# A change to a kernel

A Trainium2 kernel in raw Bass. Each change is traced through the code before it is run; then its result is given, and at the end why.

## The inputs

From the reference program:

~~~python
D_MODEL = 1024
BATCH = 1
SEQ = 256
DEPTH = 2
N_MIXERS = 2
WINDOWS = (128, 512, 2048)
DILATIONS = (1, 4, 16)
N_GROUPS = len(WINDOWS)
N_HEADS = 16
HEAD_DIM = D_MODEL // N_HEADS
ROPE_THETA = 10000.0
POOL_SIZES = (2, 4, 8, 16)
N_POOL_GROUPS = len(POOL_SIZES)
POOL_CH = D_MODEL // N_POOL_GROUPS
D_FF = ((8 * D_MODEL // 3 + 255) // 256) * 256
N_EXPERTS = 8
TOP_K = 2
D_FF_EXPERT = 7 * D_MODEL // 2
MOE_BLOCK = 256
RMS_EPS = 1e-6
MASK_VALUE = -1e30
kernel_name = 'hybrid_dilated_attn_pool_moe_trunk'
_drawn_inputs = setup_inputs
def setup_inputs(seed: int = 0) -> dict:
    key = jax.random.key(seed)
    ks = jax.random.split(key, 16)
    n_even = (DEPTH + 1) // 2
    n_odd = DEPTH // 2
    f32 = jnp.float32
    def nrm(k, shape, fan_in):
        return jax.random.normal(k, shape, f32) * (fan_in ** -0.5)
    def gain(k, shape):
        return 1.0 + 0.1 * jax.random.normal(k, shape, f32)
    return {
        'x': jax.random.normal(ks[0], (BATCH, SEQ, D_MODEL), f32),
        'mix_norm': gain(ks[1], (DEPTH, D_MODEL)),
        'ffn_norm': gain(ks[2], (DEPTH, D_MODEL)),
        'attn_w_qkv': nrm(ks[3], (n_even, D_MODEL, N_GROUPS * 3 * D_MODEL), D_MODEL),
        'attn_w_o': nrm(ks[4], (n_even, D_MODEL, D_MODEL), D_MODEL),
        'pool_w': nrm(ks[5], (n_odd, N_POOL_GROUPS, POOL_CH, POOL_CH), POOL_CH),
        'pool_scale': gain(ks[6], (n_odd, D_MODEL)),
        'dense_w_gate': nrm(ks[7], (n_even, D_MODEL, D_FF), D_MODEL),
        'dense_w_up': nrm(ks[8], (n_even, D_MODEL, D_FF), D_MODEL),
        'dense_w_down': nrm(ks[9], (n_even, D_FF, D_MODEL), D_FF),
        'moe_router': nrm(ks[10], (n_odd, D_MODEL, N_EXPERTS), D_MODEL),
        'moe_w_gate': nrm(ks[11], (n_odd, N_EXPERTS, D_MODEL, D_FF_EXPERT), D_MODEL),
        'moe_w_up': nrm(ks[12], (n_odd, N_EXPERTS, D_MODEL, D_FF_EXPERT), D_MODEL),
        'moe_w_down': nrm(ks[13], (n_odd, N_EXPERTS, D_FF_EXPERT, D_MODEL), D_FF_EXPERT),
        'final_norm': gain(ks[14], (D_MODEL,)),
    }
def setup_inputs(seed=0):
    import zlib
    import numpy as np
    out = dict(_drawn_inputs(seed))
    spreads = {}
    factors = {}
    for name, (base, spread) in spreads.items():
        noise = np.random.default_rng([zlib.crc32(name.encode()), seed]).standard_normal(out[name].shape)
        drawn = base * np.exp(spread * noise) if base else spread * noise
        out[name] = __import__('jax').numpy.asarray(drawn.astype(out[name].dtype))
    for name, factor in factors.items():
        out[name] = (out[name] * factor).astype(out[name].dtype)
    return out
~~~

## The kernel

This version passes the check below. Parts that the changes do not touch are left out, as marked.

~~~python
from contextlib import ExitStack
import concourse.bass as bass
from concourse import mybir
ALU = mybir.AluOpType
ACT = mybir.ActivationFunctionType
AX = mybir.AxisListType
F32 = mybir.dt.float32
F32R = mybir.dt.float32r
I32 = mybir.dt.int32
U32 = mybir.dt.uint32
P = 128
SEQ = 256
TT = SEQ // P
D = 1024
KD = D // P
# ... lines 16 to 23 left out
N_FB = D_FF // FB
E = 8
D_FFE = 3584
EB = 512
N_EB = D_FFE // EB
POOL_SIZES = (2, 4, 8, 16)
PG = len(POOL_SIZES)
# ... lines 31 to 34 left out
UNIT = 2048
RAW = 4
RING = 11
SPLIT = 3
N_QKV = QUARTERS * GROUPS * 3
U_WO = N_QKV
U_DENSE = U_WO + QUARTERS
U_POOL = U_DENSE + 3 * N_FB
U_MOE = U_POOL + 1
UE = 6 * N_EB
# ... lines 45 to 86 left out
ORDER += [("turn out", 0), ("scores", 12), ("piece", 0), ("piece", 1), ("turn out", 1), ("piece", 2),
          ("split", U_WO + 2), ("turn", 12), ("scores", 13), ("piece", 3), ("turn out", 2),
          ("values", 12), ("piece", 4), ("split", U_WO + 3), ("turn", 13), ("scores", 14), ("piece", 5),
          ("values", 13), ("piece", 6), ("turn", 14), ("scores", 15), ("piece", 7), ("values", 14), ("piece", 8),
          ("turn", 15), ("piece", 9), ("values", 15), ("piece", 10), ("turn out", 3), ("piece", 11),
# ... lines 92 to 101 stand in the diff
    with ctx:
        def sb(name, shape, dt=F32, scope=ctx):
            return scope.enter_context(nc.sbuf_tensor(name, shape, dt))
        def sem(name):
            return ctx.enter_context(nc.semaphore(name))
        raw = sb("raw", [P, RAW, UNIT])
        w_hi = sb("w_hi", [P, SPLIT, UNIT], F32R)
        w_lo = sb("w_lo", [P, SPLIT, UNIT], F32R)
        a_hi = sb("a_hi", [P, KD * SEQ], F32R)
        a_lo = sb("a_lo", [P, KD * SEQ], F32R)
        x = sb("x", [P, TT, D])
        twin = ExitStack()
        hn = sb("hn", [P, TT, D], F32, twin)
        twin.close()
        hn_hi = sb("hn_hi", [P, TT, D], F32R)
        rows = sb("rows", [P, 3, D])
        gain_col = sb("gain_col", [P, 4, KD])
        ident = sb("ident", [P, P])
        iota = sb("iota", [P, SEQ])
        upto = sb("upto", [P, TT, SEQ], F32R)
# ... lines 122 to 126 left out
        slot1 = sb("slot1", [P, TT, E])
        sel_r = sb("sel_r", [P, TT, E], F32R)
# ... lines 129 to 158 left out
        poolmat = sb("poolmat", [P, PG, TT, SEQ], F32R, early)
        hT = sb("hT", [P, KD, SEQ], F32, early)
        early.close()
        raw_late = sb("raw_late", [P, 3, UNIT])
# ... lines 163 to 169 stand in the diff
        h = sb("h", [P, EB])
        hT_hi = sb("hT_hi", [P, 4, P], F32R)
        hT_lo = sb("hT_lo", [P, 4, P], F32R)
        pick = sb("pick", [P, TT, P], F32R)
        place = sb("place", [P, SEQ], F32R)
        picked = rows[:, 0, :]
        token_f32 = sb("token_f32", [P, TT, 2])
        slot_info = sb("slot_info", [P, TT, E, 4], F32R)
        row_of = sb("row_of", [P, 1], U32)
# ... lines 179 to 184 stand in the diff
            if b < N_EB - 1:
                return hT_hi, hT_lo
# ... lines 187 to 191 left out
        ps = [ctx.enter_context(nc.psum_tensor(f"bank{n}", [P, 512], F32)) for n in range(8)]
# ... lines 193 to 200 left out
        hi_ready, lo_ready, unit_used = sem("hi_ready"), sem("lo_ready"), sem("unit_used")
        ss_ready, var_ready, std_ready = sem("ss_ready"), sem("var_ready"), sem("std_ready")
        ss1_ready = sem("ss1_ready")
        rstd_ready, hn_ready = sem("rstd_ready"), sem("hn_ready")
# ... lines 205 to 209 left out
        bias_ready, exp_ready = sem("bias_ready"), sem("exp_ready")
        eT_tr, eT_ready, pv_ready = sem("eT_tr"), sem("eT_ready"), sem("pv_ready")
# ... lines 212 to 225 stand in the diff
        overs_summed, routed, tie_ready = sem("overs_summed"), sem("routed"), sem("tie_ready")
        pick_ready, gather_ready = sem("pick_ready"), sem("gather_ready")
        xg_hi_ready, xg_lo_ready = sem("xg_hi_ready"), sem("xg_lo_ready")
        silu_ready, h_ready, htr_ready = sem("silu_ready"), sem("h_ready"), sem("htr_ready")
        hT_hi_ready, hT_lo_ready = sem("hT_hi_ready"), sem("hT_lo_ready")
        place_tr, place_ready = sem("place_tr"), sem("place_ready")
        y_hi_ready, y_lo_ready = sem("y_hi_ready"), sem("y_lo_ready")
        y_scaled, kept_ready, scattered, x_back = sem("y_scaled"), sem("kept_ready"), sem("scattered"), sem("x_back")
        info_hi_ready, scatter_done = sem("info_hi_ready"), sem("scatter_done")
# ... lines 235 to 237 left out
        scatter_ready, x_added, out_stored = sem("scatter_ready"), sem("x_added"), sem("out_stored")
# ... lines 239 to 248 left out
        def home(u, i=0):
            if u < U_MOE:
                return raw[:, u % RAW, :], raw_landed[u % RAW], 16 * (u // RAW + 1)
            e, j = divmod(u - U_MOE, UE)
            before, uses = ring_uses(j)
            slot = EXPERT_SLOT[j]
            return ring[slot], ring_landed[slot], 16 * (before + 1 + uses * e) + 16 * uses * i
        def split_hi(act, u, i=0):
            where, landed, value = home(u, i)
            act.wait_ge(landed, value)
            if u >= SPLIT:
                act.wait_ge(unit_used, u + 1 - SPLIT + UE * i)
            nc.scalar.activation(w_hi[:, u % SPLIT, :], where, ACT.Copy).then_inc(hi_ready, 1)
        def split_lo(dve, u, i=0):
            dve.wait_ge(hi_ready, u + 1 + UE * i)
            nc.vector.tensor_tensor(w_lo[:, u % SPLIT, :], home(u, i)[0],
                                    w_hi[:, u % SPLIT, :].bitcast(F32), ALU.subtract).then_inc(lo_ready, 1)
# ... lines 266 to 288 left out
        def gathers_before(g):
            return 0 if isinstance(g, int) and g == 0 else g - E + 1
        def placed_before(i):
            return i - E + 1
        def rstd(m, t):
            return stat[:, m, 6 + t:7 + t]
# ... lines 295 to 304 left out
        def _(sp):
# ... lines 306 to 311 left out
            for n, landed in ((0, unit0_landed), (1, raw_landed[0])):
                half = slice(n * UNIT // 2, (n + 1) * UNIT // 2)
                sp.dma_start(raw[:, 0, half], units[0][:, half]).then_inc(landed, 16)
            sp.dma_start(x[:, :, :], x_in.rearrange("(t p) d -> p t d", p=P)).then_inc(x_landed, 16)
            sp.dma_start(ident[:, :], ident_in).then_inc(ident_landed, 16)
            for dst, src in ((cos[:, :], cos_in), (sin[:, :], sin_in)):
                sp.dma_start(dst, src).then_inc(tables_landed, 16)
            load(unit_source(1), home(1))
            load(unit_source(2), home(2))
            sp.dma_start(mask[:, :, :], mask_in.rearrange("t p d -> p t d")).then_inc(mask_landed, 16)
            load(unit_source(3), home(3))
# ... lines 323 to 329 stand in the diff
                if u == 2 * RAW:
                    sp.wait_ge(tie_ready, MEMSETS)
                    for table in (hn_rows, sums):
                        for n in range(2):
                            sp.dma_start(table[EMPTY:EMPTY + P, n * EB:(n + 1) * EB], sg[:, :]).then_inc(empty_stored, 16)
                sp.wait_ge(lo_ready, u - RAW + 1)
                load(unit_source(u), home(u))
            sp.wait_ge(o_ready, N_STEP)
# ... lines 338 to 344 stand in the diff
                elif j >= RING:
                    sp.wait_ge(lo_ready, U_MOE + slot_before(j) + 1)
                elif j >= 3:
                    sp.wait_ge(lo_ready, U_MOE - RAW + j - 3 + 1)
                if j == RING - 1:
                    sp.wait_ge(hn_ready, TT)
                    sp.dma_start(hn_rows[0:SEQ, :].rearrange("(t p) d -> p t d", p=P), hn[:, :, :]).then_inc(rows_stored, 16)
                    sp.wait_ge(pool_added, PG * TT)
                    sp.dma_start(sums[0:SEQ, :].rearrange("(t p) d -> p t d", p=P), x[:, :, :]).then_inc(rows_stored, 16)
# ... lines 354 to 363 left out
            sp.wait_ge(routed, 1)
            more = sp.value_load(over_i[0:1, 0:1], min_val=0, max_val=1)
            def store_output():
                for t, ready in ((0, hn_ready), (1, out_ready)):
                    for n in range(2):
                        cols = slice(n * 512, (n + 1) * 512)
                        sp.wait_ge(ready, (TT if t == 0 else 0) + n + 1)
                        sp.dma_start(out[t * P:(t + 1) * P, cols], hn[:, t, cols]).then_inc(out_stored, 16)
                sp.wait_ge(out_stored, 16 * 2 * TT)
# ... lines 373 to 378 stand in the diff
        @block.gpsimd
        def _(pool):
# ... lines 381 to 387 left out
            for n in range(N_QKV * 2 // 3):
                pool.wait_ge(rope_read, n + 1)
                c, g, part = n // (2 * GROUPS), n // 2 % GROUPS, n % 2
                if c >= 2:
                    pool.wait_ge(scores_ready, 4 * (c - 1))
# ... lines 393 to 398 stand in the diff
            pool.dma_start(inv_count[:, :, :], inv_count_in.rearrange("(t p) g -> p t g", p=P)).then_inc(late_landed, 16)
            pool.dma_start(router_sb[:, :, :], router[0].rearrange("(k p) e -> p k e", p=P)).then_inc(late_landed, 16)
# ... lines 401 to 414 left out
        def _(act):
# ... lines 416 to 423 left out
            def split_turned(m, k):
                src = ps[4 + k // 2][:, k % 2 * SEQ:(k % 2 + 1) * SEQ]
# ... lines 426 to 543 left out
            for k in range(KD):
                act.wait_ge(tr_ready, 4 + k + 1)
                nc.scalar.activation(a_hi[:, k * SEQ:(k + 1) * SEQ], window_bank(k), ACT.Copy,
                                     scale=gain_col[:, 2, k:k + 1]).then_inc(a_hi_ready, 1)
            split_hi(act, U_MOE + 1)
            def turned_x(j):
                act.wait_ge(tr_ready, 12 + j + 1)
                nc.scalar.activation(hT[:, 2 * j:2 * j + 2, :], ps[4 + j][:, :].rearrange("p (k t) -> p k t", k=2),
                                     ACT.Copy).then_inc(hT_ready, 1)
            act.wait_ge(pool_added, 2 * TT)
            square(3, 0, 0, 0)
# ... lines 555 to 584 stand in the diff
                for j, (kind, b, half) in enumerate(MOE_SEQ):
                    if kind == "up" and half == 0:
                        act.wait_ge(unit_used, at + j)
                        act.wait_ge(h_ready, START + i * N_EB + b)
                        nc.scalar.activation(sg[:, :], ps[2 + b % 2][:, :], ACT.Silu).then_inc(silu_ready, 1)
                    if half == 1 and (kind == "gate" and b or kind == "down" and b == N_EB - 2):
                        d = b - 1 if kind == "gate" else b + 1
                        act.wait_ge(htr_ready, START + i * N_EB + d + 1)
# ... lines 593 to 605 left out
                for n in range(2):
# ... lines 607 to 612 left out
                    if by_rows and not last:
# ... lines 614 to 616 left out
                        nc.scalar.activation(y_rows[:, n * 512:(n + 1) * 512], ps[n][:, :], ACT.Copy,
                                             scale=slot_gate[:, 0:1]).then_inc(y_scaled, 1)
# ... lines 619 to 621 left out
                if not last and not by_rows:
                    gather(i + 1)
                    split_hi(act, U_MOE + UE + 2, i)
            def round_of_experts(first):
# ... lines 626 to 631 stand in the diff
                with act.Fori(0, E - 1) as e:
                    expert(e + first, False, first == 0)
# ... lines 634 to 640 left out
            def finish(first):
# ... lines 642 to 648 left out
                act.wait_ge(rstd_ready, 6)
                for n in range(2):
                    cols = slice(n * 512, (n + 1) * 512)
                    act.wait_ge(weighted_ready, n + 1)
                    nc.scalar.activation(hn[:, 1, cols], hn[:, 1, cols], ACT.Copy, scale=rstd(4, 1)).then_inc(out_ready, 1)
            more = round_of_experts(0)
# ... lines 655 to 660 stand in the diff
                round_of_experts(E)
                finish(E)
        @block.vector
        def _(dve):
# ... lines 665 to 669 left out
            def mean(m):
                dve.wait_ge(ss1_ready, m + 1)
                dve.wait_ge(ss_ready, m + 1)
                nc.vector.tensor_scalar(stat[:, m, 2:2 + TT], stat[:, m, 0:TT], 1.0 / D, EPS, ALU.mult, ALU.add)\
                    .then_inc(var_ready, 1)
            def invert(m):
# ... lines 676 to 685 stand in the diff
                        dve.wait_ge(a_hi_ready, before_these + k + 2)
                    cols = slice(k * SEQ, (k + 1) * SEQ)
                    nc.vector.scalar_tensor_tensor(a_lo[:, cols], ps[4 + k // 2][:, k % 2 * SEQ:(k % 2 + 1) * SEQ],
                                                   gain_col[:, m, k:k + 1], a_hi[:, cols].bitcast(F32),
                                                   ALU.mult, ALU.subtract).then_inc(a_lo_ready, 1)
            def split_all(m, before_these):
                split_turned(m, before_these, range(KD))
            def output_halves(c):
                dve.wait_ge(a_hi_ready, KD + c + 1)
# ... lines 695 to 733 left out
            for kind, n in ORDER:
# ... lines 735 to 737 left out
                if kind == "unit":
                    if not is_v(n):
# ... lines 740 to 745 left out
                        bank = ps[n % 2][:, :].rearrange("p (a t) -> p a t", a=2)
# ... lines 747 to 758 left out
                elif kind == "scores":
# ... lines 760 to 763 left out
                    for side in range(2):
# ... lines 765 to 768 left out
                        nc.vector.tensor_tensor_reduce(out=s_sb[:, side, :], in0=ps[3 + side][:, :], in1=mask[:, t, :],
                                                       scale=1.0, scalar=-3e38, op0=ALU.add, op1=ALU.max,
# ... lines 771 to 802 left out
            for s, (kind, b) in enumerate(DENSE_SEQ):
# ... lines 804 to 817 left out
                if (kind == "second" and b) or s == len(DENSE_SEQ) - 2:
# ... lines 819 to 821 left out
                    nc.vector.tensor_tensor(h_lo[:, :, :], dense_bank(d, 0).rearrange("p (k t) -> p k t", k=2),
                                            h_hi[:, :, :].bitcast(F32), ALU.subtract).then_inc(dlo_ready, 1)
                if s > 1 and U_DENSE + s + 2 < U_POOL:
                    split_lo(dve, U_DENSE + s + 2)
                for g in {5: (0,), 4: (1,), 3: (2, 3)}.get(len(DENSE_SEQ) - s, ()):
                    where, landed, value = home(U_POOL)
                    dve.wait_ge(landed, value)
                    dve.wait_ge(consts_landed, CONSTS)
                    part = where[:, g * 512:(g + 1) * 512].rearrange("p (k n) -> p k n", k=2)
                    scale = rows[:, 0, g * 256:(g + 1) * 256].unsqueeze(1).to_broadcast([P, 2, D // PG])
# ... lines 832 to 839 stand in the diff
                    dve.wait_ge(down_ready, 2 * t + n + 1)
                else:
                    dve.wait_ge(unit_used, U_POOL)
                cols = x[:, t, n * 512:(n + 1) * 512]
                nc.vector.tensor_tensor(cols, cols, ps[2 * t + n][:, :], ALU.add).then_inc(ffn_added, 1)
# ... lines 845 to 858 left out
            def turned_lo(k):
                dve.wait_ge(a_hi_ready, 2 * KD + QUARTERS + k + 1)
                cols = slice(k * SEQ, (k + 1) * SEQ)
                nc.vector.scalar_tensor_tensor(a_lo[:, cols], window_bank(k), gain_col[:, 2, k:k + 1], a_hi[:, cols].bitcast(F32),
                                               ALU.mult, ALU.subtract).then_inc(a_lo_ready, 1)
            def add_pooled(g, t):
                if (g, t) == (PG - 1, TT - 1):
                    dve.wait_ge(unit_used, U_POOL + 1)
                else:
                    dve.wait_ge(pooled, 2 * g + t + 1)
# ... lines 869 to 874 stand in the diff
            invert_tile(0)
# ... lines 876 to 889 left out
            turned_lo(6)
# ... lines 891 to 907 stand in the diff
                instruction.then_inc(route_step, 1)
                dve.wait_ge(route_step, steps[0])
            def normed_lo(t, n):
                cols = slice(n * 512, (n + 1) * 512)
                at = slice(t * D + n * 512, t * D + (n + 1) * 512)
                dve.wait_ge(hnsplit_hi, t + 1)
                nc.vector.tensor_tensor(a_lo[:, at], hn[:, t, cols], a_hi[:, at].bitcast(F32), ALU.subtract)\
# ... lines 915 to 921 stand in the diff
            chain(nc.vector.tensor_tensor(rank3[:, 1], rank3[:, 0], bar[:, :, :].unsqueeze(1).to_broadcast([P, TT, E, E]),
                                          ALU.is_gt))
            chain(nc.vector.tensor_reduce(rank, rank3[:, 1], AX.X, ALU.add))
            nc.vector.tensor_scalar(sel_r[:, :, :], rank, 2.0, None, ALU.is_lt).then_inc(sel_ready, 1)
# ... lines 926 to 935 stand in the diff
                chain(nc.vector.tensor_tensor(wt, ex, sel_r[:, :, :].bitcast(F32), ALU.mult))
                chain(nc.vector.tensor_reduce(rstat[:, 2:2 + TT], wt, AX.X, ALU.add))
                chain(nc.vector.reciprocal(rstat[:, 4:4 + TT], rstat[:, 2:2 + TT]))
                chain(nc.vector.tensor_tensor(gate_w[:, :, :], wt, rstat[:, 4:4 + TT].unsqueeze(2).to_broadcast([P, TT, E]),
                                              ALU.mult))
            def pick_slots(i, first):
                shift = 0 if first == 0 else P
                for t in range(TT):
# ... lines 944 to 960 stand in the diff
                cols = x[:, t, n * 512:(n + 1) * 512]
                nc.vector.scalar_tensor_tensor(cols, ps[bank][:, :], gate_w[:, t, bass.ds(i - first, 1)], cols,
                                               ALU.mult, ALU.add).then_inc(x_added, 1)
            def slots_known(i):
# ... lines 965 to 967 left out
                nc.vector.tensor_reduce(slot_gate[:, 1:2], ps[7][:, SEQ + 1:SEQ + 3], AX.X, ALU.add).then_inc(kept_ready, 1)
            def expert(i, first, last):
# ... lines 970 to 1008 left out
                for n in range(2):
                    dve.wait_ge(y_hi_ready, 2 * placed_before(i) + n + 1)
                    cols = slice(n * 512, (n + 1) * 512)
# ... lines 1012 to 1018 stand in the diff
                for q in range(len(SCATTER)):
                    add_scattered(i, first, q)
                    if q % 2 and not last:
                        split_lo(dve, U_MOE + UE + 3 + q // 2, i)
# ... lines 1023 to 1032 stand in the diff
                    for c in (0, 3):
                        nc.vector.tensor_tensor(slot_info[:, :, :, c], token_f32[:, :, 0:1].to_broadcast([P, TT, E]),
                                                slot1[:, :, :], ALU.subtract).then_inc(token_ready, 1)
                    dve.wait_ge(info_hi_ready, 1)
                    nc.vector.tensor_tensor(slot_info[:, :, :, 2], gate_w[:, :, :], slot_info[:, :, :, 1].bitcast(F32),
                                            ALU.subtract).then_inc(token_ready, 1)
# ... lines 1039 to 1053 left out
            def finish(first):
                dve.wait_ge(x_added, START + 4 * (first + 1))
                for n in range(2):
                    cols = slice(n * 512, (n + 1) * 512)
                    nc.vector.tensor_tensor(hn[:, 1, cols], x[:, 1, cols], rows[:, 2, cols], ALU.mult).then_inc(weighted_ready, 1)
# ... lines 1059 to 1062 left out
                nc.vector.reciprocal(stat[:, 4, 6:6 + TT], stat[:, 4, 4:4 + TT]).then_inc(rstd_ready, 1)
                dve.wait_ge(rstd_ready, 6)
                for n in range(2):
# ... lines 1066 to 1080 stand in the diff
                round_of_experts(E)
                finish(E)
        @block.tensor
        def _(pe):
# ... lines 1085 to 1229 left out
            def window(k, t):
# ... lines 1231 to 1233 left out
                last = nc.tensor.matmul(window_bank(k), (y_hi, y_lo)[t][:, c], moving, start=False, stop=t == TT - 1,
                                        skip_group_check=True)
# ... lines 1236 to 1238 left out
            def pool_map(g):
                pe.wait_ge(a_lo_ready, turned_before + 2 * g + 2)
                for t in range(TT):
                    if g >= 2:
                        pe.wait_ge(pool_added, 2 * (g - 2) + t + 1)
                    for k in (2 * g, 2 * g + 1):
                        hi, lo = act_of(k, t)
                        last = product(pool_bank(g, t), hi, lo, halves(U_POOL, k * 256, 256), k == 2 * g, k == 2 * g + 1)
                    last.then_inc(unit_used if (g, t) == (PG - 1, TT - 1) else pooled, 1)
# ... lines 1248 to 1254 stand in the diff
                for k in range(4 * n, 4 * n + 4):
                    window(k, 0)
# ... lines 1257 to 1261 left out
            pe.wait_ge(lo_ready, U_POOL + 1)
            for g in range(2):
                for k in (2 * g, 2 * g + 1):
# ... lines 1265 to 1308 stand in the diff
                if b == 0 and not main:
                    pe.wait_ge(x_added, START + 4 * placed_before(i))
                for q in range(4):
                    last = nc.tensor.transpose(ps[6][:, q * P:(q + 1) * P], h[:, q * P:(q + 1) * P], ident[:, :])
# ... lines 1313 to 1327 left out
            def unit(i, j, last_one, main):
                by_rows = main and not last_one
                at = U_MOE + i * UE
# ... lines 1331 to 1338 stand in the diff
                    elif b > 1:
                        pe.wait_ge(h_ready, START + i * N_EB + b - 1)
                if kind == "down" and half == 0:
                    pe.wait_ge(hT_lo_ready, START + i * N_EB + b + 1)
                    if b == 0 and main:
                        pe.wait_ge(y_scaled, START + 2 * i)
                    elif b == 0:
                        pe.wait_ge(y_lo_ready, START + 2 * placed_before(i))
# ... lines 1347 to 1363 left out
                else:
                    bank = ps[(2 if kind == "gate" else 4) + b % 2]
# ... lines 1366 to 1388 left out
                if (kind, b, half) == ("down", N_EB - 2, 0):
                    turn_hidden(i, N_EB - 1, main)
            def scatter(i, last_one):
                pe.wait_ge(place_ready, placed_before(i) + 1)
                for q, (n, t, bank) in enumerate(SCATTER):
# ... lines 1394 to 1424 stand in the diff
                    pe.wait_ge(routed, 1)
                    slot_sums(0)
# ... lines 1427 to 1429 left out
            pe.sem_inc(htr_ready, START)
# ... lines 1431 to 1438 left out
def shape_constants():
# ... lines 1440 to 1446 left out
    for t in range(TT):
        rows = slice(t * P, (t + 1) * P)
# ... lines 1449 to 1461 left out
    ident = np.eye(P, dtype=np.float32)
    iota = np.tile(np.arange(1, SEQ + 1, dtype=np.float32), (P, 1))
    upto = np.triu(np.ones((SEQ, SEQ), np.float32))
    token = np.stack([np.arange(SEQ, dtype=np.float32) + 1 - EMPTY, np.arange(SEQ, dtype=np.float32) % P + EMPTY], axis=1)
    return order, dict(mask_in=mask, cos_in=cos, sin_in=sin, ident_in=ident, iota_in=iota,
                       upto_in=upto, poolmat_in=pool, inv_count_in=inv_count, token_in=np.ascontiguousarray(token))
INPUTS = ("x", "mix_norm", "ffn_norm", "attn_w_qkv", "attn_w_o", "pool_w", "pool_scale", "dense_w_gate",
          "dense_w_up", "dense_w_down", "moe_router", "moe_w_gate", "moe_w_up", "moe_w_down", "final_norm")
def packed_units(arrays):
# ... lines 1471 to 1473 left out
    units = np.empty((U_MOE, P, UNIT), np.float32)
# ... lines 1475 to 1491 left out
    expert_units = np.empty((UE, E, P, UNIT), np.float32)
    for j, (kind, b, half) in enumerate(MOE_SEQ):
# ... lines 1494 to 1499 left out
def kernel(**inputs):
# ... lines 1501 to 1505 left out
    arrays = {name: np.ascontiguousarray(inputs[name]) for name in INPUTS}
# ... lines 1507 to 1510 left out
    arrays = by_name
    packed, packed_experts = packed_units(arrays)
    for name in ("attn_w_qkv", "attn_w_o", "pool_w", "dense_w_gate", "dense_w_up", "dense_w_down",
                 "moe_w_gate", "moe_w_up", "moe_w_down"):
        del arrays[name]
    arrays["units"] = packed
    arrays["expert_units"] = packed_experts
# ... lines 1518 to 1524 stand in the diff
    args.append(nc.dram_tensor("out_0", (SEQ, D), F32, kind="ExternalOutput").ap())
    program(nc, *args)
    r = run_bass_kernel_spmd(nc, [{f"in_{name}": a for name, a in arrays.items()}], core_ids=[0])
    y = np.empty((1, SEQ, D), np.float32)
    y[0, order] = r.results[0]["out_0"]
    return y
~~~

## The check

Each version is built for the chip and then run in the instruction-level simulator with its race detector on. The run must end, and the outputs must be finite and agree with the reference within bounds. A version can fail by a data race, a semaphore race, a deadlock, NaN or inf, wrong values, a read of memory that it has not written, or a refusal by the build. The simulator fills memory that was never written with NaN and refuses most reads of bytes that still belong to an earlier tile. The race detector takes semaphore waits and drains, with what follows from them, as order. Queue order serves between TensorE's matmuls and transposes, except in the row-tile case below; on another engine it does not order a compute instruction's write after an earlier compute instruction's read, whatever the distance. It also counts as data races, when nothing orders them, two engines on one PSUM bank and 32-partition quadrant, reads included; two matmuls from different row tiles of one tiling mode into one bank and quadrant; and two Pool instructions in which different Q7 cores both read or both write the same 16 partitions, the cores being counted from each operand's start partition. A wait on an engine's compute instruction covers its earlier compute instructions. Most reads of SBUF or PSUM bytes last written under another tensor's name are refused, padding included.

## Change 1, to the kernel above

~~~diff
--- before.py
+++ after.py
@@ -92,10 +92,10 @@
           ("piece", 12), ("piece", 13), ("split", U_WO + 4), ("piece", 14), ("turn x", 0), ("piece", 15),
           ("turn x", 1), ("split", U_WO + 5), ("split", U_WO + 6)]
 START = 1
-CONSTS = 16 * 5
+CONSTS = 16 * 4
 EMPTY = SEQ
 SCATTER = ((0, 0, 7), (0, 1, 6), (1, 0, 3), (1, 1, 5))
-def program(nc, x_in, xT_in, ffn_norm, pool_scale, router, final_norm, units, expert_units, mask_in, cos_in, sin_in, ident_in, iota_in,
+def program(nc, x_in, xT_in, pool_scale, router, final_norm, units, expert_units, mask_in, cos_in, sin_in, ident_in, iota_in,
             upto_in, poolmat_in, inv_count_in, token_in,
             gain_col_in, out):
     ctx = ExitStack()
@@ -163,7 +163,8 @@
         y_hi = sb("y_hi", [P, D], F32R)
         y_lo = sb("y_lo", [P, D], F32R)
         router_sb = sb("router_sb", [P, KD, E])
-        router_g = sb("router_g", [P, KD, E])
+        router_g = sb("router_g", [P, KD, 32])
+        fold = sb("fold", [P, E])
         xg_hi = sb("xg_hi", [P, KD, P], F32R)
         xg_lo = sb("xg_lo", [P, KD, P], F32R)
         sg = sb("sg", [P, EB])
@@ -179,6 +180,8 @@
         target = sb("target", [P, 1], U32)
         slot_gate = sb("slot_gate", [P, 2])
         y_rows = rows[:, 1, :]
+        partial = rows[:, 1, 0:SEQ]
+        pick_scaled = rows[:, 1, SEQ:2 * SEQ].rearrange("p (t s) -> p t s", t=TT)
         hn_rows = nc.dram_tensor("hn_rows", (SEQ + P, D), F32, kind="Internal").ap()
         sums = nc.dram_tensor("sums", (SEQ + P, D), F32, kind="Internal").ap()
         def hidden_T(b):
@@ -212,14 +215,16 @@
         rinv_ready, rinv_spread, o_ready = sem("rinv_ready"), sem("rinv_spread"), sem("o_ready")
         rinv_turned, rinv_T_ready = sem("rinv_turned"), sem("rinv_T_ready")
         piece_ready, wo_added = sem("piece_ready"), sem("wo_added")
-        router_ready = sem("router_ready")
+        router_ready, router_zeroed = sem("router_ready"), sem("router_zeroed")
         dsilu_ready, dh_ready, dtr_ready = sem("dsilu_ready"), sem("dh_ready"), sem("dtr_ready")
         down_ready = sem("down_ready")
         dhi_ready, dlo_ready, ffn_added = sem("dhi_ready"), sem("dlo_ready"), sem("ffn_added")
         pool_hi_ready, pool_lo_ready, poolmat_ready = sem("pool_hi_ready"), sem("pool_lo_ready"), sem("poolmat_ready")
         pooled, pool_added, pool_w_scaled = sem("pooled"), sem("pool_added"), sem("pool_w_scaled")
         upto_landed = sem("upto_landed")
-        hnsplit_hi, hnsplit_lo = sem("hnsplit_hi"), sem("hnsplit_lo")
+        hnsplit_hi, hnsplit_lo, hn_back = sem("hnsplit_hi"), sem("hnsplit_lo"), sem("hn_back")
+        partial_ready, partial_out, scaled_ready = sem("partial_ready"), sem("partial_out"), sem("scaled_ready")
+        first_half_lo = sem("first_half_lo")
         hT_ready, logits_ready, route_step = sem("hT_ready"), sem("logits_ready"), sem("route_step")
         shifted_ready, weights_exp = sem("shifted_ready"), sem("weights_exp")
         sel_ready, prefix_ready, over_ready = sem("sel_ready"), sem("prefix_ready"), sem("over_ready")
@@ -323,7 +328,6 @@
             for dst, src in ((iota[:, :], iota_in),
                              (token_f32[:, :, :], token_in.rearrange("(t p) c -> p t c", p=P)),
                              (rows[:, 0, :], pool_scale[0:1, :].to_broadcast([P, D])),
-                             (rows[:, 1, :], ffn_norm[1:2, :].to_broadcast([P, D])),
                              (rows[:, 2, :], final_norm.rearrange("(a n) -> a n", a=1).to_broadcast([P, D]))):
                 sp.dma_start(dst, src).then_inc(consts_landed, 16)
             for u in range(RAW, U_MOE):
@@ -338,7 +342,7 @@
             late = {7: (unit_used, U_POOL),
                     8: (tr_ready, 12),
                     9: (logits_ready, 1),
-                    10: (hnsplit_lo, 2 * TT)}
+                    10: (hn_ready, TT)}
             for j in range(UE):
                 if j in late:
                     sp.wait_ge(*late[j])
@@ -373,6 +377,9 @@
             with sp.If(more == 0):
                 store_output()
             with sp.Else():
+                sp.wait_ge(lo_ready, U_MOE + E * UE)
+                sp.dma_start(hn[:, :, :], hn_rows[0:SEQ, :].rearrange("(t p) d -> p t d", p=P)).then_inc(hn_back, 16)
+                sp.wait_ge(hnsplit_lo, 2 * TT)
                 with sp.Fori(0, E) as e:
                     expert(e + E, e)
                 store_output()
@@ -393,6 +400,7 @@
                 nc.gpsimd.tensor_tensor(qkT[:, c % 2, part, g].rearrange("p a t -> p (a t)"), roped[:, n % 2],
                                         rot[:, n % 2], ALU.add).then_inc(rope_ready, 1)
             pool.wait_ge(o_ready, N_STEP)
+            nc.gpsimd.memset(router_g[:, :, :], 0.0).then_inc(router_zeroed, 1)
             pool.dma_start(upto[:, :, :], upto_in.rearrange("(t p) n -> p t n", p=P)).then_inc(upto_landed, 16)
             pool.dma_start(poolmat[:, :, :, :].rearrange("p g t n -> p (g t) n"),
                            poolmat_in.rearrange("g (t p) n -> p (g t) n", p=P)).then_inc(poolmat_ready, 16)
@@ -555,30 +563,29 @@
             square(3, 1, 0, 1)
             turned_x(0)
             turned_x(1)
+            turned_x(2)
+            turned_x(3)
             act.wait_ge(pool_added, 4 * TT)
             square(3, 0, 1, 2)
             square(3, 1, 1, 3)
-            turned_x(2)
-            turned_x(3)
             act.wait_ge(var_ready, 5)
             nc.scalar.activation(stat[:, 3, 4:4 + TT], stat[:, 3, 2:2 + TT], ACT.Sqrt).then_inc(std_ready, 1)
-            act.wait_ge(unit_used, U_POOL + 1)
+            act.wait_ge(rstd_ready, 5)
             for t in range(TT):
-                act.wait_ge(hn_ready, t + 1)
-                nc.scalar.activation(a_hi[:, t * D:(t + 1) * D], hn[:, t, :], ACT.Copy).then_inc(hnsplit_hi, 1)
-            split_hi(act, U_MOE + 2)
+                nc.scalar.activation(hn[:, t, :], x[:, t, :], ACT.Copy, scale=rstd(3, t)).then_inc(hn_ready, 1)
             load_table(ACT.Exp, 3)
             def softmax_exp():
                 act.wait_ge(shifted_ready, 1)
                 for t in range(TT):
                     nc.scalar.activation(route[:, t, 2, :], route[:, t, 1, :], ACT.Exp, scale=rstd(3, t)).then_inc(weights_exp, 1)
             def gathered_hi(n):
-                nc.scalar.activation(xg_hi[:, 4 * n:4 * n + 4, :],
-                                     ps[(3, 5)[n]][:, :].rearrange("p (k s) -> p k s", k=4), ACT.Copy)\
-                    .then_inc(xg_hi_ready, 1)
+                for q in range(4):
+                    k = 4 * n + q
+                    nc.scalar.activation(xg_hi[:, k, :], ps[(3, 5)[n]][:, q * P:(q + 1) * P], ACT.Copy,
+                                         scale=gain_col[:, 3, k:k + 1]).then_inc(xg_hi_ready, 1)
             def gather(g):
                 for n in range(2):
-                    act.wait_ge(gather_ready, 4 * gathers_before(g) + 2 * n + 1)
+                    act.wait_ge(gather_ready, 2 * gathers_before(g) + n + 1)
                     gathered_hi(n)
             def expert(i, last, by_rows):
                 at = U_MOE + i * UE
@@ -626,6 +633,8 @@
                 if not first:
                     softmax_exp()
                 gather(first)
+                if not first:
+                    split_hi(act, U_MOE + 2)
                 load_table(ACT.Silu, 1)
                 if not first:
                     split_hi(act, U_MOE + 3)
@@ -655,6 +664,9 @@
             with act.If(more == 0):
                 finish(0)
             with act.Else():
+                act.wait_ge(hn_back, 16)
+                for t in range(TT):
+                    nc.scalar.activation(a_hi[:, t * D:(t + 1) * D], hn[:, t, :], ACT.Copy).then_inc(hnsplit_hi, 1)
                 split_hi(act, U_MOE + E * UE)
                 split_hi(act, U_MOE + E * UE + 1)
                 split_hi(act, U_MOE + E * UE + 2)
@@ -676,10 +688,6 @@
                 dve.wait_ge(std_ready, m + 1)
                 nc.vector.reciprocal(stat[:, m, 6:6 + TT], stat[:, m, 4:4 + TT]).then_inc(rstd_ready, 1)
                 dve.wait_ge(rstd_ready, m + 1)
-            def normed(m, row):
-                for t in range(TT):
-                    nc.vector.scalar_tensor_tensor(hn[:, t, :], x[:, t, :], rstd(m, t), rows[:, row, :],
-                                                   ALU.mult, ALU.mult).then_inc(hn_ready, 1)
             def split_turned(m, before_these, tiles):
                 for k in tiles:
                     if k % 2 == 0:
@@ -832,8 +840,11 @@
                     nc.vector.tensor_tensor(part, part, scale, ALU.mult).then_inc(pool_w_scaled, 1)
                 if s == len(DENSE_SEQ) - 5:
                     dve.wait_ge(late_landed, 32)
-                    nc.vector.tensor_tensor(router_g[:, :, :], router_sb[:, :, :],
+                    dve.wait_ge(router_zeroed, 1)
+                    nc.vector.tensor_tensor(router_g[:, :, 0:E], router_sb[:, :, :],
                                             gain_col[:, 3, :].unsqueeze(2).to_broadcast([P, KD, E]), ALU.mult)\
+                        .then_inc(router_ready, 1)
+                    nc.vector.tensor_reduce(fold[:, :], ident[:, :].rearrange("p (g c) -> p c g", g=4)[:, 0:E, :], AX.X, ALU.add)\
                         .then_inc(router_ready, 1)
             def add_down(t, n):
                 if 2 * t + n < 3:
@@ -869,6 +880,8 @@
                 cols = x[:, t, g * 256:(g + 1) * 256]
                 nc.vector.scalar_tensor_tensor(cols, pool_bank(g, t), inv_count[:, t, g:g + 1], cols,
                                                ALU.mult, ALU.add).then_inc(pool_added, 1)
+            for counter in (h_ready, hT_lo_ready, x_added, y_lo_ready, y_scaled, scatter_done):
+                dve.sem_inc(counter, START)
             add_down(0, 0)
             add_down(0, 1)
             mean_of_tile(0)
@@ -891,17 +904,23 @@
             add_pooled(1, 0)
             turned_lo(7)
             add_pooled(1, 1)
-            split_lo(dve, U_MOE)
             for g in range(2, PG):
                 for t in range(TT):
                     add_pooled(g, t)
+            def first_unit_lo(half, ready):
+                c = slice(half * UNIT // 2, (half + 1) * UNIT // 2)
+                nc.vector.tensor_tensor(w_lo[:, U_MOE % SPLIT, c], home(U_MOE)[0][:, c],
+                                        w_hi[:, U_MOE % SPLIT, c].bitcast(F32), ALU.subtract).then_inc(ready, 1)
+            dve.wait_ge(hi_ready, U_MOE + 1)
+            first_unit_lo(0, first_half_lo)
+            dve.wait_ge(partial_ready, 1)
+            nc.vector.tensor_copy(partial, ps[0][:, 0:SEQ]).then_inc(partial_out, 1)
             dve.wait_ge(ssq_ready, 8)
             nc.vector.scalar_tensor_tensor(stat[:, 3, 2:2 + TT], ssq[:, 1, 0, :], EPS, ssq[:, 1, 1, :], ALU.add, ALU.add)\
                 .then_inc(var_ready, 1)
             dve.wait_ge(std_ready, 5)
             nc.vector.reciprocal(stat[:, 3, 6:6 + TT], stat[:, 3, 4:4 + TT]).then_inc(rstd_ready, 1)
             dve.wait_ge(rstd_ready, 5)
-            normed(3, 1)
             steps = [0]
             def chain(instruction):
                 steps[0] += 1
@@ -915,7 +934,7 @@
                     .then_inc(hnsplit_lo, 1)
             lg, shifted, ex, rank, sel, wt, far, _spare = (route[:, :, n, :] for n in range(8))
             dve.wait_ge(logits_ready, 1)
-            chain(nc.vector.tensor_copy(lg, ps[0][:, 0:TT * E].rearrange("p (t e) -> p t e", t=TT)))
+            chain(nc.vector.tensor_copy(lg, ps[1][:, 0:TT * E].rearrange("p (t e) -> p t e", t=TT)))
             other = lg.unsqueeze(2).to_broadcast([P, TT, E, E])
             own = lg.unsqueeze(3).to_broadcast([P, TT, E, E])
             chain(nc.vector.tensor_tensor(rank3[:, 0], other, own, ALU.subtract))
@@ -926,10 +945,9 @@
             chain(nc.vector.tensor_reduce(rstat[:, 0:TT], lg, AX.X, ALU.max))
             nc.vector.tensor_tensor(shifted, lg, rstat[:, 0:TT].unsqueeze(2).to_broadcast([P, TT, E]), ALU.subtract)\
                 .then_inc(shifted_ready, 1)
-            normed_lo(0, 0)
             dve.wait_ge(sel_ready, 1)
             dve.wait_ge(prefix_ready, 1)
-            chain(nc.vector.tensor_tensor(slot1[:, :, :], ps[1][:, 0:TT * E].rearrange("p (t e) -> p t e", t=TT),
+            chain(nc.vector.tensor_tensor(slot1[:, :, :], ps[2][:, 0:TT * E].rearrange("p (t e) -> p t e", t=TT),
                                           sel_r[:, :, :].bitcast(F32), ALU.mult))
             def softmax_weights():
                 dve.wait_ge(weights_exp, TT)
@@ -944,17 +962,11 @@
                     nc.vector.tensor_scalar(pick[:, t, :], iota[:, shift:shift + P], slot1[:, t, bass.ds(i - first, 1)],
                                             None, ALU.is_equal).then_inc(pick_ready, 1)
             def picked_lo(i, n):
-                dve.wait_ge(xg_hi_ready, 2 * (i + 1) + n + 1)
-                nc.vector.tensor_tensor(xg_lo[:, 4 * n:4 * n + 4, :],
-                                        ps[(3, 5)[n]][:, :].rearrange("p (k s) -> p k s", k=4),
-                                        xg_hi[:, 4 * n:4 * n + 4, :].bitcast(F32), ALU.subtract).then_inc(xg_lo_ready, 1)
-            def gather(g, unit_between=None):
-                for n in range(2):
-                    if n and unit_between is not None:
-                        split_lo(dve, unit_between)
-                    dve.wait_ge(gather_ready, 4 * gathers_before(g) + 2 * n + 2)
-                    nc.vector.tensor_copy(xg_lo[:, 4 * n:4 * n + 4, :],
-                                          ps[(2, 4)[n]][:, :].rearrange("p (k s) -> p k s", k=4)).then_inc(xg_lo_ready, 1)
+                for q in range(4):
+                    k = 4 * n + q
+                    dve.wait_ge(xg_hi_ready, KD * (i + 1) + 4 * n + 4)
+                    nc.vector.scalar_tensor_tensor(xg_lo[:, k, :], ps[(3, 5)[n]][:, q * P:(q + 1) * P], gain_col[:, 3, k:k + 1],
+                                                   xg_hi[:, k, :].bitcast(F32), ALU.mult, ALU.subtract).then_inc(xg_lo_ready, 1)
             def add_scattered(i, first, q):
                 n, t, bank = SCATTER[q]
                 dve.wait_ge(scatter_ready, 4 * placed_before(i) + q + 1)
@@ -1012,7 +1024,8 @@
                     nc.vector.tensor_tensor(y_lo[:, cols], ps[n][:, :], y_hi[:, cols].bitcast(F32), ALU.subtract)\
                         .then_inc(y_lo_ready, 1)
                 if not last:
-                    gather(i + 1)
+                    for n in range(2):
+                        picked_lo(i, n)
                     split_lo(dve, U_MOE + UE + 2, i)
                 elif not first:
                     dve.wait_ge(x_back, 16)
@@ -1023,10 +1036,14 @@
             def round_of_experts(first):
                 if first:
                     pick_slots(first, first)
-                    gather(first)
+                    for n in range(2):
+                        picked_lo(first - 1, n)
                 else:
                     softmax_weights()
-                    gather(first, U_MOE + 1)
+                    for n in range(2):
+                        picked_lo(-1, n)
+                    split_lo(dve, U_MOE + 1)
+                    pick_slots(0, 0)
                     chain(nc.vector.tensor_scalar(far, slot1[:, :, :], float(P), None, ALU.is_gt))
                     nc.vector.tensor_reduce(over[:, 0:1], far, AX.XY, ALU.add).then_inc(over_ready, 1)
                     nc.vector.tensor_copy(slot_info[:, :, :, 1], gate_w[:, :, :]).then_inc(info_hi_ready, 1)
@@ -1066,15 +1083,17 @@
                     cols = slice(n * 512, (n + 1) * 512)
                     nc.vector.scalar_tensor_tensor(hn[:, 0, cols], x[:, 0, cols], rstd(4, 0), rows[:, 2, cols],
                                                    ALU.mult, ALU.mult).then_inc(hn_ready, 1)
-            for counter in (h_ready, hT_lo_ready, x_added, y_lo_ready, y_scaled, scatter_done):
-                dve.sem_inc(counter, START)
-            pick_slots(0, 0)
-            for t, n in ((1, 0), (0, 1), (1, 1)):
-                normed_lo(t, n)
+            for t in range(TT):
+                nc.vector.tensor_scalar(pick_scaled[:, t, :], iota[:, 0:P], slot1[:, t, 0:1], rstd(3, t),
+                                        ALU.is_equal, ALU.mult).then_inc(scaled_ready, 1)
+            first_unit_lo(1, lo_ready)
             more = round_of_experts(0)
             with dve.If(more == 0):
                 finish(0)
             with dve.Else():
+                for t in range(TT):
+                    for n in range(2):
+                        normed_lo(t, n)
                 split_lo(dve, U_MOE + E * UE)
                 split_lo(dve, U_MOE + E * UE + 1)
                 split_lo(dve, U_MOE + E * UE + 2)
@@ -1248,7 +1267,7 @@
             def keep_warm(bank, times):
                 for _ in range(times):
                     nc.tensor.matmul(bank[:, 0:P], ones[:, :], ones[:, :], start=True, stop=True)
-            keep_warm(ps[7], 10)
+            keep_warm(ps[7], 6)
             pe.wait_ge(poolmat_ready, 16)
             for n in range(2):
                 pe.wait_ge(pool_lo_ready, n + 1)
@@ -1265,44 +1284,59 @@
                     pe.wait_ge(a_lo_ready, turned_before + k + 1)
                     window(4 + k, 1)
                 pool_map(g)
-            pool_map(2)
-            pool_map(3)
-            def logits(tiles):
+            def logit_parts(tiles):
                 for k in tiles:
                     if k % 2 == 0:
                         pe.wait_ge(hT_ready, k // 2 + 1)
-                    for t in range(TT):
-                        last = nc.tensor.matmul(ps[0][:, t * E:(t + 1) * E], hT[:, k, t * P:(t + 1) * P], router_g[:, k, :],
-                                                start=k == 0 and t == 0, stop=k == KD - 1, skip_group_check=True)
+                    c = k % 4 * 32
+                    last = nc.tensor.matmul(ps[0][c:c + 32, 0:SEQ], router_g[:, k, :], hT[:, k, :], start=k < 4, stop=k >= 4)
                 return last
-            pe.wait_ge(router_ready, 1)
+            pool_map(2)
             pe.wait_ge(a_lo_ready, turned_before + KD)
             turn(x, 0)
+            pe.wait_ge(pool_added, 2 * TT)
             turn(x, 1)
-            pe.wait_ge(pool_added, PG * TT)
+            pool_map(3)
+            pe.wait_ge(pool_added, 3 * TT)
             turn(x, 2)
+            pe.wait_ge(router_ready, 2)
+            logit_parts(range(4))
+            pe.wait_ge(pool_added, 4 * TT)
             turn(x, 3)
-            logits(range(KD)).then_inc(logits_ready, 1)
+            logit_parts(range(4, KD)).then_inc(partial_ready, 1)
+            pe.wait_ge(partial_out, 1)
+            for t in range(TT):
+                last = nc.tensor.matmul(ps[1][:, t * E:(t + 1) * E], partial[:, t * P:(t + 1) * P], fold[:, :], start=True, stop=True)
+            last.then_inc(logits_ready, 1)
             keep_warm(ps[4], 4)
             pe.wait_ge(upto_landed, 16)
             pe.wait_ge(sel_ready, 1)
             for t in range(TT):
                 for k in range(TT):
-                    last = nc.tensor.matmul(ps[1][:, t * E:(t + 1) * E], upto[:, k, t * P:(t + 1) * P], sel_r[:, k, :],
+                    last = nc.tensor.matmul(ps[2][:, t * E:(t + 1) * E], upto[:, k, t * P:(t + 1) * P], sel_r[:, k, :],
                                             start=k == 0, stop=k == TT - 1)
             last.then_inc(prefix_ready, 1)
             keep_warm(ps[4], 3)
+            def first_gather():
+                pe.wait_ge(scaled_ready, TT)
+                for n in range(2):
+                    for q in range(4):
+                        for t in range(TT):
+                            c = (4 * n + q) * P
+                            last = nc.tensor.matmul(ps[(3, 5)[n]][:, q * P:(q + 1) * P], x[:, t, c:c + P],
+                                                    pick_scaled[:, t, :], start=t == 0, stop=t == TT - 1)
+                    last.then_inc(gather_ready, 1)
             def gather(g):
+                pe.wait_ge(hnsplit_lo, 2 * TT)
                 for n in range(2):
-                    for src, bank in ((a_hi, ps[(3, 5)[n]]), (a_lo, ps[(2, 4)[n]])):
-                        if src is a_lo:
-                            pe.wait_ge(hnsplit_lo, 2 * (n + 1))
-                        for q in range(4):
-                            for t in range(TT):
-                                c = t * D + (4 * n + q) * P
-                                last = nc.tensor.matmul(bank[:, q * P:(q + 1) * P], src[:, c:c + P],
-                                                        pick[:, t, :], start=t == 0, stop=t == TT - 1)
-                        last.then_inc(gather_ready, 1)
+                    for q in range(4):
+                        for t in range(TT):
+                            c = t * D + (4 * n + q) * P
+                            nc.tensor.matmul(ps[(3, 5)[n]][:, q * P:(q + 1) * P], a_hi[:, c:c + P], pick[:, t, :],
+                                             start=t == 0, stop=False)
+                            last = nc.tensor.matmul(ps[(3, 5)[n]][:, q * P:(q + 1) * P], a_lo[:, c:c + P], pick[:, t, :],
+                                                    start=False, stop=t == TT - 1)
+                    last.then_inc(gather_ready, 1)
             def turn_hidden(i, b, main):
                 pe.wait_ge(h_ready, START + i * N_EB + b + 1)
                 pe.wait_ge(hT_lo_ready, START + i * N_EB + b)
@@ -1331,8 +1365,8 @@
                 kind, b, half = MOE_SEQ[j]
                 u = U_MOE + j
                 if kind == "gate" and b == 0:
-                    pe.wait_ge(xg_hi_ready, 2 * i + half + 1)
-                    pe.wait_ge(xg_lo_ready, 2 * i + half + 1)
+                    pe.wait_ge(xg_hi_ready, KD * i + 4 * half + 4)
+                    pe.wait_ge(xg_lo_ready, KD * i + 4 * half + 4)
                 if kind == "gate" and half == 0:
                     if b == 1 and not main:
                         pe.wait_ge(x_added, START + 4 * placed_before(i))
@@ -1394,31 +1428,36 @@
                     if t == 0:
                         pe.wait_ge(y_lo_ready, START + 2 * placed_before(i) + n + 1)
                     if q == 2 and not last_one:
-                        pe.wait_ge(xg_hi_ready, 2 * i + 4)
-                        pe.wait_ge(xg_lo_ready, 2 * i + 4)
+                        pe.wait_ge(xg_hi_ready, KD * (i + 2))
+                        pe.wait_ge(xg_lo_ready, KD * (i + 2))
                     cols = slice(n * 512, (n + 1) * 512)
                     nc.tensor.matmul(ps[bank][:, :], place[:, t * P:(t + 1) * P], y_hi[:, cols], start=True, stop=False)
                     nc.tensor.matmul(ps[bank][:, :], place[:, t * P:(t + 1) * P], y_lo[:, cols], start=False, stop=True)\
                         .then_inc(scatter_ready, 1)
             def expert(i, first, last_one):
                 main = first == 0
-                for j in range(1, UE):
+                for j in range(2, UE):
                     unit(i, j, last_one, main)
                 if not last_one:
                     if not main:
                         pe.wait_ge(pick_ready, TT * (i + 2))
                         gather(i + 1)
                     unit(i + 1, 0, False, main)
+                    unit(i + 1, 1, False, main)
                 if last_one or not main:
                     scatter(i, last_one)
             def round_of_experts(first):
-                pe.wait_ge(pick_ready, TT * (first + 1))
                 if first:
+                    pe.wait_ge(pick_ready, TT * (first + 1))
                     pe.wait_ge(x_added, START + 4)
-                pe.wait_ge(hnsplit_hi, TT)
-                gather(first)
+                    pe.wait_ge(hnsplit_hi, TT)
+                    gather(first)
+                else:
+                    first_gather()
                 unit(first, 0, False, first == 0)
+                unit(first, 1, False, first == 0)
                 if not first:
+                    pe.wait_ge(pick_ready, TT)
                     pe.wait_ge(over_ready, 1)
                     nc.tensor.matmul(ps[7][:, 0:1], ones[:, :], over[:, 0:1], start=True, stop=True)\
                         .then_inc(overs_summed, 1)
@@ -1518,7 +1557,7 @@
     arrays.update(constants)
     columns = np.stack([arrays["mix_norm"][0], arrays["ffn_norm"][0], arrays["mix_norm"][1], arrays["ffn_norm"][1]])
     arrays["gain_col"] = np.ascontiguousarray(columns.reshape(4 * KD, P).T)
-    del arrays["mix_norm"]
+    del arrays["mix_norm"], arrays["ffn_norm"]
     nc = bacc.Bacc("TRN2", target_bir_lowering=False, num_devices=1)
     args = [nc.dram_tensor(f"in_{name}", a.shape, mb.dt.from_np(a.dtype), kind="ExternalInput").ap()
             for name, a in arrays.items()]
~~~

### Trace

1. The hunks, in order.
- `CONSTS` goes from 80 to 64; the `ffn_norm` argument goes.
- `router_g` widens to [P, KD, 32]; new `fold` [P, E]; `partial` and `pick_scaled` are views of `rows[:, 1]`.
- New semaphores: `router_zeroed`, `hn_back`, `partial_ready`, `partial_out`, `scaled_ready`, `first_half_lo`.
- SP: the `rows[:, 1]` load goes; `late[10]` waits on `hn_ready`; the Else branch reloads `hn`.
- Pool: a memset of `router_g`.
- ACT: `turned_x(2)` and `turned_x(3)` move before the `pool_added` 8 wait; ACT writes `hn`; `gathered_hi` becomes four scaled copies; `split_hi(U_MOE + 2)` moves; the `a_hi` split moves to Else.
- DVE: `normed` goes; `router_g[:, :, 0:E]` and `fold` are written; the `START` increments move earlier; `split_lo(U_MOE)` is cut in halves; `partial` is copied from ps[0]; logits come from ps[1], the prefix from ps[2]; `picked_lo` replaces `gather`.
- PE: logits as column tiles in ps[0], folded into ps[1]; `turn` and `pool_map` interleave; `first_gather`; unit 1 moves next to unit 0.
- Host: `ffn_norm` is deleted from `arrays`.

2. Counts. One of the five constant loads goes, so `16 * 4` matches. `router_ready` gets two increments and PE waits for 2. `hn_ready` still gets TT = 2, now from ACT. `gather_ready` gets 2 per gather, and ACT waits `2 * gathers_before(g) + n + 1`, which is 1 and 2 for g = 0. `xg_hi_ready` gets 8 per gather: `picked_lo(-1, n)` waits 4 and 8, and PE's gate halves wait `KD * i + 4 * half + 4`, also 4 and 8 at i = 0. ACT's by-rows `gathered_hi` call stands in left-out lines. These counts agree.

3. Does the reordering close a cycle? PE runs `pool_map(2)`, `turn(x, 0)`, wait `pool_added` 4, `turn(x, 1)`, `pool_map(3)`, wait 6, `turn(x, 2)`. ACT's `turned_x(3)` waits `tr_ready` 16, which needs `pool_added` 8 on PE, which needs DVE's `add_pooled(3, 1)` and `unit_used` U_POOL + 1 from `pool_map(3)`. None of these waits on ACT's later instructions. DVE waits `hi_ready` U_MOE + 1, met by a split before `split_hi(act, U_MOE + 1)`, then `partial_ready`, which needs `hT_ready` 4 from ACT. `ssq_ready` 8 follows from the squares after it. No cycle appears. The wait guarding `turn(x, 0)` against `add_pooled(0, t)` is `pool_added` 1 and 2 inside `pool_map(2)`, and that covers columns 0:256.

4. `router_g` and `fold`. The memset follows `pool.wait_ge(o_ready, N_STEP)`, and DVE waits `router_zeroed` 1 before writing columns 0:8. Both names are declared after `early.close()`, so they may sit over early tensors; `router_sb` and `poolmat` are loaded behind the same wait, but the layout is left out and is not settled here. `fold[p, c]` sums `ident[p, 32g + c]` over g, giving 1 where p % 32 = c. A strided SBUF reduce on DVE is legal. ps[0] partitions 0 to 127 are all written, four column tiles of 32, each started at k < 4 in its own quadrant. The Trainium skill, "PSUM — Partial Sum Buffer", says groups in different quadrants of a bank are independent and column tiles may share a bank. Partitions 8 to 31 of each tile hold zeros, so the fold gives the full logit. Whether the builder accepts an output at partition 96 is not printed; the skill names 0/32/64/96 as valid tile starts.

5. ps[0], ps[1], ps[2] against the pooled banks. `logit_parts(range(4))` writes ps[0] after `pool_added` 6 only, where the old code waited for 8. `pool_bank` is left out. The wait `2 * (g - 2) + t + 1` shows group g reusing the bank of g − 2, so group 3 shares with group 1, and whether that is ps[0] cannot be read. ps[1] is written after `partial_out`, and ps[2] after `sel_ready`, both behind all of DVE's `add_pooled`.

6. `rows[:, 1]`. `partial` is written by DVE before PE's fold reads it (`partial_out`). `pick_scaled` is written after `chain` on `slot1`, and read behind `scaled_ready` 2. Operands are fp32 with two fp32 pointer scalars, which is legal. `rstd(3, t)` is covered by `dve.wait_ge(rstd_ready, 5)`. The later `y_rows` write on ACT follows `xg_hi` copies that waited on `gather_ready`, so it is ordered after PE's reads.

7. The halves of unit U_MOE. Half 0 increments `first_half_lo`, and no printed line waits on it. Half 1 increments `lo_ready`, and a wait on a DVE compute instruction covers its earlier compute instructions, so PE's `lo_ready` wait covers both. The order of `lo_ready` increments stays U_MOE, U_MOE + 1.

8. ACT's new write of `hn`. It follows `rstd_ready` 5, which follows every `add_pooled`. Earlier readers of `hn_hi` or `hn` include PE's `window` matmuls, which precede `pool_map(3)` and so `pool_added` 8. The `hn_rows` store waits `hn_ready` 2. This closes.

9. `late[10]`: what did the old wait protect? `hn` is allocated in `twin` and released, then `hn_hi` takes its bytes. The ring has 11 slots, built in left-out lines. Slot 9 waits on `logits_ready`, the end of `hT`'s use. Slot 10 waited on `hnsplit_lo` 4, the end of `normed_lo`, which reads `hn` and `a_hi` and writes `a_lo`. `a_hi` and `a_lo` are reread in the second round, so the buffer freed is `hn`, [P, 2, 1024], exactly UNIT. The new Else reload of `hn` behind `lo_ready` U_MOE + E·UE agrees with this. At j = 10 = RING − 1, the printed lines wait `hn_ready` 2 and store `hn` to `hn_rows`, and the load comes in left-out lines 354 to 363. A load into `hn` needs the store's read of `hn` ordered before it. The passing code had the same store at that point, so a `rows_stored` wait in those lines is likely, but it is unseen. The only other reader of `hn` in round 0 was `normed_lo`, now gone, so `hn_ready` suffices for engines.

10. `x` read by `first_gather`. PE reads `x` after `scaled_ready`, which follows all pooled adds. The next write of `x` is the `x_back` load or `add_scattered`, both far behind `gather_ready`. Values: `x · rstd` picked in fp32, times `gain_col[:, 3]`, equals the normed row. `hn_rows` holds rows without the gain, and `gathered_hi` and `picked_lo` now apply it. This is consistent.

11. Banks 3 and 5. `picked_lo` waits for all four ACT copies of a bank, 4 or 8, before DVE reads it, so ACT and DVE never share a bank. Groups per q in one bank finish before the next `start`. `first_gather` writes ps[5] after ACT's `turned_x(1)` read, covered by `hT_ready`. Unit 1 now runs before `slot_sums`; it is the second gate half into ps[2], written after `slot1`'s read through `scaled_ready`. ACT issues `split_hi(U_MOE + 2)` after `gather(0)`, and PE needs only units 0 and 1 before `over_ready`. DVE gives `split_lo(U_MOE + 1)`, `pick_slots` and `over_ready` in that order, with no cycle. `pick_slots` at i = 0 reads `slot1`, already chained.

12. The `START` increments now precede `add_down`. They are sequencer increments on DVE's own queue, ahead of every later producer, and ACT's `y_scaled` increments come far behind PE waits on DVE.

13. Weighing. No printed line gives a certain fault. The open points include the unseen `pool_bank` against the early ps[0] write, the load into ring slot 10, and the builder at partition 96. The riskiest new access is `logit_parts(range(4))` into ps[0], guarded by `pe.wait_ge(pool_added, 3 * TT)`. The forecast is a pass, with a PSUM bank race as the likeliest alternative.

Verdict before the run: it passes the check (chance of passing: 62 in 100).

### Result

The version passed the check. It also gave the right result on a Trainium2 chip.

## Why change 1 passed

A near version failed with a data race:

~~~text
PsumBankConflict: PSUM bank conflict (core 0): DVE READ(bank3) and the earlier Activation READ(bank3) both use PSUM bank 3, partitions 0-31, and nothing orders them: the earlier instruction is Activation instruction #263 and engine DVE is only synchronized with Activation instructions through #260.
Prior Instruction I-1856 : ACT Activation out=[dt.float32r@xg_hi_set+384:[[1024, 128], [1, 128]]] in=[dt.float32@bank3_set+384:[[512, 128], [1, 128]], 0, dt.float32@gain_col_set+27:[[32, 128], [1, 1]], 0] func=ActivationFunctionType.Copy  update:S[xg_hi_ready]++1
[cut]
~~~

From that version to this one:

~~~diff
--- before.py
+++ after.py
@@ -965,5 +965,5 @@
                 for q in range(4):
                     k = 4 * n + q
-                    dve.wait_ge(xg_hi_ready, KD * (i + 1) + k + 1)
+                    dve.wait_ge(xg_hi_ready, KD * (i + 1) + 4 * n + 4)
                     nc.vector.scalar_tensor_tensor(xg_lo[:, k, :], ps[(3, 5)[n]][:, q * P:(q + 1) * P], gain_col[:, 3, k:k + 1],
                                                    xg_hi[:, k, :].bitcast(F32), ALU.mult, ALU.subtract).then_inc(xg_lo_ready, 1)
~~~

The easiest place to break is `picked_lo`. The change splits `gathered_hi` into four scaled ACT copies per bank and makes DVE read the same ps[3] or ps[5]. The rule comes from the check and from the Trainium skill, "PSUM — Partial Sum Buffer": two engines on one bank and quadrant collide, reads against reads included, even on disjoint columns.

The line that holds it is `dve.wait_ge(xg_hi_ready, KD * (i + 1) + 4 * n + 4)`. For `picked_lo(-1, n)` it waits for 4 and 8, so all four ACT reads of a bank end before DVE's first read. In the kernel before the change, one ACT copy covered the whole bank, so the wait `2 * (i + 1) + n + 1` already did this.

The near version waited `KD * (i + 1) + k + 1`, which is 1 for k = 0. The message names I-1856, ACT's copy of `bank3_set+384` with `gain_col_set+27`: row 3, k = 3, since 3 · 8 + 3 = 27. DVE was synchronized through #260, three instructions short of #263. The DVE read is therefore likely the q = 0 one. That wait ordered `xg_hi[:, 0, :]` but not the bank.

The trace in hindsight. Step 11 decided it: "`picked_lo` waits for all four ACT copies of a bank, 4 or 8"; the last step named another access as riskiest.

Step 3 is right in "that covers columns 0:256" as the guard of `turn(x, 0)`. `turned_x(j)` copies chunks 2j and 2j + 1, and the printed `pool_added` 4, 6, 8 precede turns 1 to 3, which fits its reading.

Step 9 is false in "The only other reader of `hn` in round 0 was `normed_lo`": the old ACT copy into `a_hi` read `hn` too. The change moves that copy to the Else branch as well, so the step's conclusion stands. Steps 2, 4, 5 and 9 rested on left-out lines; step 9 guessed that slot 10 is `hn`, and step 11 took unit 1's bank from the left-out `MOE_SEQ`. The pass settles `pool_bank` against ps[0], slot 10, and the output at partition 96.

To carry over. When one engine's read of a PSUM bank is split into column pieces and a second engine reads the same bank and quadrant, check that the second engine waits for the count of the last piece of that bank, not just for the piece whose SBUF result it needs, unless the later pieces are themselves ordered after the second engine's read.
